# A change to a kernel

A Trainium2 kernel in raw Bass. Each change is traced through the code before it is run; then its result is given, and at the end why.

## The inputs

From the reference program:

~~~python
D_MODEL = 2048
BATCH = 1
SEQ = 256
DEPTH = 2
N_MIXERS = 2
N_HEADS = 16
HEAD_DIM = D_MODEL // N_HEADS
ATTN_WIDTH = N_HEADS * HEAD_DIM
MOBA_BLOCK = 256
MOBA_TOPK = 3
Q_CHUNK = 8
ROPE_THETA = 10000.0
CONV_WIDTH = D_MODEL
CONV_K = 31
RMS_EPS = 1e-6
LN_EPS = 1e-5
NEG = -1e30
N_ATTN_LAYERS = (DEPTH + 1) // 2
N_CONV_LAYERS = DEPTH // 2
kernel_name = "hybrid_moba_conformer_sandwich"
_drawn_inputs = setup_inputs
def setup_inputs(seed: int = 0) -> dict:
    key = jax.random.key(seed)
    ks = jax.random.split(key, 16)
    f32 = jnp.float32
    nrm = lambda k, shape, scale: jax.random.normal(k, shape, f32) * scale
    return {
        "x": nrm(ks[0], (BATCH, SEQ, D_MODEL), 1.0),
        "pre_norm_g": 1.0 + nrm(ks[1], (DEPTH, D_MODEL), 0.05),
        "post_norm_g": 1.0 + nrm(ks[2], (DEPTH, D_MODEL), 0.05),
        "attn_w_in": nrm(ks[3], (N_ATTN_LAYERS, D_MODEL, 4 * ATTN_WIDTH), D_MODEL ** -0.5),
        "attn_w_out": nrm(ks[4], (N_ATTN_LAYERS, ATTN_WIDTH, D_MODEL), ATTN_WIDTH ** -0.5),
        "conv_w_in": nrm(ks[5], (N_CONV_LAYERS, D_MODEL, 3 * CONV_WIDTH), D_MODEL ** -0.5),
        "conv_b_in": nrm(ks[6], (N_CONV_LAYERS, 2 * CONV_WIDTH), 0.02),
        "conv_w_dw": nrm(ks[7], (N_CONV_LAYERS, CONV_K, CONV_WIDTH), CONV_K ** -0.5),
        "conv_b_dw": nrm(ks[8], (N_CONV_LAYERS, CONV_WIDTH), 0.02),
        "conv_ln_g": 1.0 + nrm(ks[9], (N_CONV_LAYERS, CONV_WIDTH), 0.05),
        "conv_ln_b": nrm(ks[10], (N_CONV_LAYERS, CONV_WIDTH), 0.02),
        "conv_w_out": nrm(ks[11], (N_CONV_LAYERS, CONV_WIDTH, D_MODEL), CONV_WIDTH ** -0.5),
        "conv_b_out": nrm(ks[12], (N_CONV_LAYERS, D_MODEL), 0.02),
    }
def setup_inputs(seed=0):
    import zlib
    import numpy as np
    out = dict(_drawn_inputs(seed))
    spreads = {}
    factors = {'conv_b_in': 4.332, 'conv_ln_b': 4.847}
    for name, (base, spread) in spreads.items():
        noise = np.random.default_rng([zlib.crc32(name.encode()), seed]).standard_normal(out[name].shape)
        drawn = base * np.exp(spread * noise) if base else spread * noise
        out[name] = __import__('jax').numpy.asarray(drawn.astype(out[name].dtype))
    for name, factor in factors.items():
        out[name] = (out[name] * factor).astype(out[name].dtype)
    return out
~~~

## The kernel

This version passes the check below. Parts that the changes do not touch are left out, as marked.

~~~python
import numpy as np
from contextlib import ExitStack
import concourse.bass as bass
from concourse import mybir
P = 128
SEQ = 256
D = 2048
MT = SEQ // P
KT = D // P
NCOL = 512
SL_K = 2
SLICES = KT // SL_K
RING = 4
LOADS = 4
G = 4
NG = D // NCOL
HALF = 64
TAPS = 31
PAD = TAPS - 1
UW = PAD + SEQ
SCALE = float(P) ** -0.5
RMS_EPS = 1e-6
LN_EPS = 1e-5
S_QKVZ = 0
S_OUT0 = S_QKVZ + 4 * NG * SLICES
S_AG = S_OUT0 + NG * SLICES
S_Z = S_AG + 2 * NG * SLICES
S_OUT1 = S_Z + NG * SLICES
V_PRE0, V_PRE1, V_BA, V_BG, V_BDW, V_LNG, V_LNB = range(0, 7 * KT, KT)
NPRE = 2 * KT
NVEC = 5 * KT
ROOT_AT = 30
FINAL_AT = (28, 30)
ROWS_AT = (7, 9, 11, 26)
LEAD = 2
SPLIT_AFTER = ((0,), (1,), (2,), (3,), (4, 5), (6,), (7, 8), (9,))
SQUARES_AFTER = (1, 2, 3, 5)
STAGED = (4, 1)
OUT_PARTS = [slice(0, 128), slice(128, 384), slice(384, 768), slice(768, 1088), slice(1088, 1408)]
POOL_COLS = slice(OUT_PARTS[-1].stop, D)
DW_ROWS = TAPS * KT // 4
def build(nc, x, pre_g, post_g, w_in0, w_out0, w_in1, b_in, w_dw, b_dw, ln_g, ln_b, w_out1, b_out,
          rope_cos, rope_sin, identity, causal, out):
    f32, f32r = mybir.dt.float32, mybir.dt.float32r
    ALU, ACT, AX = mybir.AluOpType, mybir.ActivationFunctionType, mybir.AxisListType
    ctx = ExitStack()
    with ctx:
        def sem(name):
            return ctx.enter_context(nc.semaphore(name))
        arena = ctx.enter_context(nc.sbuf_tensor("arena", [P, 207 * 256], f32))
        KB = 1024
        base = nc.sbuf_base - 207 * KB
        def at(name, offset, shape, dt=f32):
            size = 4
            for n in shape[1:]:
                size *= n
            if dt == mybir.dt.bfloat16:
                size //= 2
            assert offset + size <= 207 * KB, name
            return nc.alloc_sbuf_tensor_at(name, shape, dt, offset=base + offset)
        raw = at("raw", 0, [P, LOADS, 4, NCOL])
        w_hi = at("w_hi", 32 * KB, [P, RING, SL_K, NCOL], f32r)
        w_lo = at("w_lo", 48 * KB, [P, RING, SL_K, NCOL], f32r)
        xrow = at("xrow", 64 * KB, [P, MT, D])
        A = 80 * KB
# ... lines 66 to 68 left out
        B = 112 * KB
# ... lines 70 to 73 left out
        y1 = at("y1", B, [P, MT, D])
        gpost1 = at("gpost1", B + 16 * KB, [P, D])
        bout = at("bout", B + 24 * KB, [P, D])
# ... lines 77 to 89 left out
        yg1 = at("yg1", A, [P, MT, D])
        vT_hi = at("vT_hi", Dr, [P, KT, SEQ], f32r)
        vT_lo = at("vT_lo", Dr + 16 * KB, [P, KT, SEQ], f32r)
        C = 176 * KB
# ... lines 94 to 98 left out
        junk1 = at("junk1", C + 16 * KB, [P, NCOL])
# ... lines 100 to 102 left out
        pre_rows = at("pre_rows", C + 2 * KB + 512, [NPRE, P])
        vec = at("vec", C + 20 * KB, [P, NPRE + NVEC])
        taps = at("taps", C + 20 * KB + 512, [P, TAPS * KT])
        cos_t = at("cos_t", C + 22 * KB + 512, [P, MT, P])
        sin_t = at("sin_t", C + 23 * KB + 512, [P, MT, P])
        ident = at("ident", C + 24 * KB + 512, [P, P])
        mask = at("mask", C + 25 * KB, [P, P])
        small = at("small", C + 25 * KB + 512, [P, 128])
        ident_b = at("ident_b", C + 26 * KB, [P, P], mybir.dt.bfloat16)
        mask_b = at("mask_b", C + 26 * KB + 256, [P, P], mybir.dt.bfloat16)
        idle = at("idle", C + 26 * KB + 512, [P, NCOL], mybir.dt.bfloat16)
        ssq = small[:, 2:10].rearrange("p (m n) -> p m n", m=MT)
        mean_sq = small[:, 10:12]
        mean_sum = small[:, 0:2]
        mean_part = small[:, 110:112]
        rms = [small[:, 12 + 2 * i:14 + 2 * i] for i in range(4)]
        row_max = small[:, 20:28].rearrange("p (h m) -> p h m", h=G)
        neg_max = small[:, 28:36].rearrange("p (h m) -> p h m", h=G)
        row_sum = small[:, 36:44].rearrange("p (h m) -> p h m", h=G)
        inv_sum = small[:, 44:52].rearrange("p (h m) -> p h m", h=G)
        bn = small[:, 52:100].rearrange("p (m n s) -> p m n s", m=MT, n=NG)
        mv = small[:, 100:104].rearrange("p (m s) -> p m s", m=MT)
        rstd = small[:, 104:106]
        var_eps = small[:, 106:108]
        m_half = small[:, 108:110]
        acc = ctx.enter_context(nc.psum_tensor("acc", [P, 2, MT, NCOL], f32))
        X = [ctx.enter_context(nc.psum_tensor(f"X{i}", [P, NCOL], f32)) for i in range(4)]
        raw_ready = [sem(f"raw_ready{i}") for i in range(LOADS)]
        hi_ready = [sem(f"hi_ready{i}") for i in range(RING)]
        lo_ready = [sem(f"lo_ready{i}") for i in range(RING)]
        w_used = [sem(f"w_used{i}") for i in range(RING)]
        rows_out = sem("rows_out")
        acc_read = sem("acc_read")
# ... lines 136 to 151 left out
        ssq_ready = sem("ssq_ready")
        ms_ready = sem("ms_ready")
        rms_ready = sem("rms_ready")
# ... lines 155 to 178 left out
        c_ready = sem("c_ready")
        bn_ready = sem("bn_ready")
        mv_ready = sem("mv_ready")
        var_ready = sem("var_ready")
        rstd_ready = sem("rstd_ready")
        norm_ready = sem("norm_ready")
        fT_done = sem("fT_done")
        silu_ready = sem("silu_ready")
        t_ready = sem("t_ready")
        vhi_ready, vlo_ready = sem("vhi_ready"), sem("vlo_ready")
        y_ready = sem("y_ready")
        yg_ready = sem("yg_ready")
        o_ready = sem("o_ready")
        row0_done = sem("row0_done")
        part_ready = sem("part_ready")
        scaled = sem("scaled")
        o_pool = sem("o_pool")
        stored = sem("stored")
        block = ctx.enter_context(nc.Block())
        def cols(w):
            return w.rearrange("(t p) n -> p t n", p=P)
        def rounds(first, it, per, s):
            return it * (per // RING) + (first + s) // RING + 1
        def loaded(first, it, per, s):
            n = it * (per // 2 // LOADS) + (first + s) // 2 // LOADS + 1
            if first == S_AG:
                return 16 * n + 16 * (n - S_AG // 2 // LOADS)
            return 16 * n + (16 * ((S_Z - S_AG) // 2 // LOADS) if first > S_AG else 0)
        def rd(t, slot):
            return t[:, slot].bitcast(f32)
        @block.sync
        def _(sp):
            def load(first, it, per, j, w, col):
                u = first // 2 + j
                slot = u % LOADS
                if first or not isinstance(it, int) or it or j >= LOADS:
                    for i in (0, 1):
                        sp.wait_ge(lo_ready[(2 * u + i) % RING],
                                   rounds(first - 2 * LOADS, it, per, 2 * j + i))
                kg = j % 4
                sp.dma_start(raw[:, slot], cols(w)[:, 4 * kg:4 * kg + 4, bass.ds(col, NCOL)]
                             ).then_inc(raw_ready[slot], 16)
            xv = x.rearrange("b (m p) n -> p (b m) n", p=P)
            c = slice(0, SEQ)
            sp.dma_start(xrow[:, :, c], xv[:, :, c]).then_inc(x0_in, 16)
            sp.dma_start(ident[:], identity).then_inc(ident_in, 16)
            wv = cols(w_in0[0])
            def half_load(n, half, done):
                k = 2 * SL_K * n + SL_K * half
                sp.dma_start(raw[:, n, half * SL_K:(half + 1) * SL_K], wv[:, k:k + SL_K, 0:NCOL]).then_inc(done, 16)
            half_load(0, 0, half_in[0])
            c = slice(SEQ, NCOL)
            sp.dma_start(xrow[:, :, c], xv[:, :, c]).then_inc(x_in[0], 16)
            half_load(0, 1, raw_ready[0])
            for n in range(1, NG):
                c = slice(n * NCOL, (n + 1) * NCOL)
                sp.dma_start(xrow[:, :, c], xv[:, :, c]).then_inc(x_in[n], 16)
                if n == 1:
                    half_load(1, 0, half_in[1])
# ... lines 238 to 240 left out
            for v, rows, src in ((V_BA, 2 * KT, b_in), (V_BDW, KT, b_dw), (V_LNG, KT, ln_g), (V_LNB, KT, ln_b)):
                sp.dma_start(vec_rows[v - NPRE:v - NPRE + rows, :], src.rearrange("l (t c) -> (l t) c", c=P)
                             ).then_inc(vec_in, 16)
            sp.dma_start(cos_t[:], rope_cos).then_inc(rope_in, 16)
            sp.dma_start(sin_t[:], rope_sin).then_inc(rope_in, 16)
            sp.dma_start(mask[:], causal).then_inc(rope_in, 16)
            sp.dma_start(dw_rows[:], w_dw[0].rearrange("k (t c) -> (k t) c", c=P)
                         .rearrange("(q r) c -> r q c", r=DW_ROWS)).then_inc(dw_in, 16)
# ... lines 249 to 253 left out
            for j in range(16):
                load(S_OUT0, 0, 32, j, w_out0[0], (j // 4) * NCOL)
                if j == 3:
                    sp.wait_ge(w_used[RING - 1], rounds(S_OUT0, 0, 0, -1))
                    sp.dma_start(gpost0[:], post_g[0:1].to_broadcast([P, D])).then_inc(gpost0_in, 16)
            with sp.Fori(0, NG) as i:
                for j in range(8):
                    u = S_AG // 2 + j
                    for r in (0, 1):
                        sp.wait_ge(lo_ready[(2 * u + r) % RING], rounds(S_AG - 2 * LOADS, i, 16, 2 * j + r))
                    kg = j % 4
                    for e in (0, 1):
                        sp.dma_start(raw[:, u % LOADS, :, e * SEQ:(e + 1) * SEQ],
                                     cols(w_in1[0])[:, 4 * kg:4 * kg + 4,
                                                    bass.ds(i * NCOL + (j // 4) * SEQ + e * D, SEQ)]
                                     ).then_inc(raw_ready[u % LOADS], 16)
            with sp.Fori(0, NG) as n:
                for j in range(4):
                    load(S_Z, n, 8, j, w_in1[0], n * NCOL + 2 * D)
            for j in range(16):
                load(S_OUT1, 0, 32, j, w_out1[0], (j // 4) * NCOL)
                if j == 5:
                    sp.wait_ge(fT_done, NG)
                    sp.dma_start(gpost1[:], post_g[1:2].to_broadcast([P, D])).then_inc(bcast1_in, 16)
                    sp.dma_start(bout[:], b_out[0:1].to_broadcast([P, D])).then_inc(bcast1_in, 16)
            ov = out.rearrange("b (m p) n -> p (b m) n", p=P)
            for n, c in enumerate(OUT_PARTS):
                sp.wait_ge(o_ready, n + 1)
                sp.dma_start(ov[:, :, c], xrow[:, :, c]).then_inc(stored, 16)
                if n in (2, 3):
                    sp.wait_ge(o_pool, n - 1)
                    sp.dma_start(ov[:, n - 2, POOL_COLS], xrow[:, n - 2, POOL_COLS]).then_inc(stored, 16)
            sp.wait_ge(stored, 16 * (len(OUT_PARTS) + MT))
        @block.tensor
        def _(pe):
            def slice_products(first, it, per, s, hi, lo, by_row=False):
                slot = s % RING
                par = ((first + s) // SLICES) % 2
                pe.wait_ge(lo_ready[slot], rounds(first, it, per, s))
                order = [(i, m) for i in range(SL_K) for m in range(MT)]
                if by_row:
                    order.sort(key=lambda im: im[1])
                for n, (i, m) in enumerate(order):
                    k = SL_K * (s % SLICES) + i
                    rows = slice(m * P, (m + 1) * P)
                    a = acc[:, par, m]
                    nc.tensor.matmul(a, hi[:, k, rows], w_hi[:, slot, i], start=(k == 0), stop=False)
                    nc.tensor.matmul(a, hi[:, k, rows], w_lo[:, slot, i], start=False, stop=False)
                    last = nc.tensor.matmul(a, lo[:, k, rows], w_hi[:, slot, i], start=False,
                                            stop=(k == KT - 1))
                    if by_row and n == SL_K - 1:
                        last.then_inc(row0_done, 1)
                last.then_inc(w_used[slot], 1)
            def pair_T(rows, bank, tile):
                for i in range(2):
                    for m in range(MT):
                        last = nc.tensor.transpose(bank[:, i * SEQ + m * P:i * SEQ + (m + 1) * P],
                                                   rows[:, m, (tile + i) * P:(tile + i + 1) * P], ident[:])
                return last
            def acc_free(b):
                o = b - 2
                if 0 <= o < 32:
                    pe.wait_ge(rows_out, o + 1)
                if 16 <= o < 20:
                    pe.wait_ge(acc_read, o - 15)
                if o >= 32:
                    pe.wait_ge(y_ready, MT * (o - 31))
            def input_T(layer, h):
                if layer == 0:
# ... lines 323 to 330 left out
                if h >= 4:
                    pe.wait_ge(xlo_ready, SLICES * layer + h - 3)
                pair_T(xrow, X[h % 4], 2 * h).then_inc(xT_done, 1)
            def staged_products(layer, first, h):
                slot = h % RING
# ... lines 336 to 341 left out
                for p, (xs, ws, needs) in enumerate(passes):
                    for which, count in needs:
                        pe.wait_ge(which, count)
                    for i in range(SL_K):
                        k = SL_K * h + i
                        for m in range(MT):
                            last = nc.tensor.matmul(acc[:, first // SLICES % 2, m], xs[:, k, m * P:(m + 1) * P],
                                                    ws[:, slot, i], start=(k == 0 and p == 0), stop=False)
                last.then_inc(w_used[slot], 1)
            def first_block(layer, first, per):
                for h in range(SLICES):
                    if h < STAGED[layer]:
                        staged_products(layer, first, h)
                    else:
                        pe.wait_ge(xlo_ready, SLICES * layer + h + 1)
                        slice_products(first, 0, per, h, xT_hi, xT_lo)
                    if h + 2 < SLICES:
                        input_T(layer, h + 2)
            def keep_clock(n):
                for _ in range(n):
                    nc.tensor.matmul(acc[:, 0, 0], idle[:, 0:P], idle[:], start=True, stop=True)
# ... lines 363 to 366 left out
            pe.wait_ge(pre_in, 16)
            nc.tensor.transpose(X[3][:, 0:NPRE], pre_rows[:], ident[0:NPRE, 0:NPRE]).then_inc(vec_T, 1)
            keep_clock(5)
            input_T(0, 1)
            first_block(0, S_QKVZ, 32)
            def scores(g, h):
                s = X[h]
                nc.tensor.matmul(s[:, P:2 * P], qT[:, h, P:SEQ], kT[:, h, 0:P], start=True, stop=True)
                diagonal = s[:].rearrange("p (i t k) -> p i t k", i=2, t=2)[:, :, 0]
                nc.tensor.matmul(diagonal, ident_b[:], mask_b[:].rearrange("p (i k) -> p i k", i=1)
                                 .to_broadcast([P, 2, P]), start=True, stop=False)
                nc.tensor.matmul(s[:, 0:P], qT[:, h, 0:P], kT[:, h, 0:P], start=False, stop=False)
                nc.tensor.matmul(s[:, 2 * P:3 * P], qT[:, h, P:SEQ], kT[:, h, P:SEQ], start=False, stop=True
                                 ).then_inc(s_done, 1)
            def probs_T(g, h):
                pe.wait_ge(p_ready, G * g + h + 1)
                for i in range(3):
                    last = nc.tensor.transpose(X[h][:, i * P:(i + 1) * P], probs[:, h, i * P:(i + 1) * P], ident[:])
                last.then_inc(pT_done, 1)
            def values(g):
                pe.wait_ge(pT_ready, G * (g + 1))
                pe.wait_ge(rows_out, 4 * g + 3)
                for h in range(G):
                    c = slice(h * P, (h + 1) * P)
                    nc.tensor.matmul(X[0][:, c], pT[:, h, 0:P], v_row[:, 0, c], start=True, stop=True)
                    nc.tensor.matmul(X[1][:, c], pT[:, h, P:2 * P], v_row[:, 0, c], start=True, stop=False)
                    last = nc.tensor.matmul(X[1][:, c], pT[:, h, 2 * P:3 * P], v_row[:, 1, c],
                                            start=False, stop=True)
                last.then_inc(pv_done, 1)
            def gated_T(g):
                pe.wait_ge(u_ready, g + 1)
                pair_T(u_row, X[2], 0)
                pair_T(u_row, X[3], 2).then_inc(uT_done, 1)
# ... lines 400 to 458 left out
            def conv_input_pair(h, buf, first):
                pe.wait_ge(rows_out, 20 + h + 1)
                if not first:
                    pe.wait_ge(sig_ready, h)
                pair_T(ag_row[:, buf], X[0], 0)
                pair_T(ag_row[:, buf], X[1], 2).then_inc(agT_done, 1)
# ... lines 465 to 479 left out
            def conv_rows(j):
                pe.wait_ge(conv_done, G * (j + 1))
                if j:
                    pe.wait_ge(c_ready, MT * j)
                else:
                    pe.wait_ge(sig_ready, 2 * NG)
                for m in range(MT):
                    for c in range(G):
                        last = nc.tensor.transpose(X[3 - 3 * m][:, c * P:(c + 1) * P],
                                                   cT[:, G * j + c, m * P:(m + 1) * P], ident[:])
                    last.then_inc(cR_done, 1)
            def final_T(n):
                pe.wait_ge(norm_ready, n + 1)
                pe.wait_ge(rows_out, 28 + n + 1)
                if n:
                    pe.wait_ge(silu_ready, n)
                    pe.wait_ge(t_ready, n)
                for b in range(2):
                    pair_T(c_row, X[b], 4 * n + 2 * b)
                    last = pair_T(z_row1, X[2 + b], 4 * n + 2 * b)
                last.then_inc(fT_done, 1)
            for s in range(4 * SLICES):
                if s % SLICES == 0:
                    acc_free(28 + s // SLICES)
                slice_products(S_Z, 0, 0, s, xT_hi, xT_lo)
                if s == 1:
                    conv_input_pair(2 * NG - 1, 1, False)
                if s in ROWS_AT:
                    conv_rows(ROWS_AT.index(s))
                if s in FINAL_AT:
                    final_T(FINAL_AT.index(s))
            for s in range(4 * SLICES):
                if s % SLICES == 0:
                    acc_free(32 + s // SLICES)
                if s < SLICES and s % 2 == 0:
                    pe.wait_ge(vlo_ready, s // 2 + 1)
                slice_products(S_OUT1, 0, 0, s, vT_hi, vT_lo, by_row=(s == 4 * SLICES - 1))
                if s in (0, 2):
                    final_T(2 + s // 2)
        @block.scalar
        def _(act):
            def high(first, it, per, s):
                u = first // 2 + s // 2
                slot = s % RING
                if isinstance(it, int) and first + it == 0 and s in (0, 2):
                    act.wait_ge(half_in[s // 2], 16)
                else:
                    act.wait_ge(raw_ready[u % LOADS], loaded(first, it, per, s))
                if first or not isinstance(it, int) or it or s >= RING:
                    act.wait_ge(w_used[slot], rounds(first - RING, it, per, s))
                half = s % 2
                nc.scalar.activation(w_hi[:, slot], raw[:, u % LOADS, 2 * half:2 * half + 2], ACT.Copy
                                     ).then_inc(hi_ready[slot], 1)
            def block_rows(first, it, per, s, dst, scale, func=ACT.Copy):
                act.wait_ge(w_used[RING - 1], rounds(first, it, per, s))
                par = ((first + s) // SLICES) % 2
                for m in range(MT):
                    last = nc.scalar.activation(dst[:, m], acc[:, par, m], func, scale=scale[:, m:m + 1])
                last.then_inc(rows_out, 1)
            def input_high(layer, n, vcol):
                act.wait_ge(xT_done, SLICES * layer + n + 1)
                for c in range(2):
                    t = 2 * n + c
                    last = nc.scalar.activation(
                        xT_hi[:, t], X[n % 4][:, c * SEQ:(c + 1) * SEQ], ACT.Copy,
                        scale=vec[:, vcol + t:vcol + t + 1])
                last.then_inc(xhi_ready, 1)
            def squares(junk, row, m, n, before):
                if before:
                    act.wait_ge(ssq_ready, before)
                nc.scalar.activation(junk, row, ACT.Square, accum_out=ssq[:, m, n:n + 1]).then_inc(ssq_ready, 1)
            act.dma_start(pre_rows[:], pre_g.rearrange("l (t c) -> (l t) c", c=P)).then_inc(pre_in, 16)
            act.wait_ge(vec_T, 1)
            nc.scalar.activation(vec[:, 0:NPRE], X[3][:, 0:NPRE], ACT.Copy).then_inc(vec_ready, 1)
            act.wait_ge(vec_ready, 1)
            def input_squares(junk, n, m, before):
                squares(junk, xrow[:, m, n * NCOL:(n + 1) * NCOL], m, n, before)
# ... lines 557 to 568 left out
            def heads_high(g):
                act.wait_ge(uT_done, g + 1)
                for b in range(2):
                    last = nc.scalar.activation(uT_hi[:, bass.ds(g * 4 + 2 * b, 2)], X[2 + b][:], ACT.Copy)
                last.then_inc(uhi_ready, 1)
            def group_end(s, g):
                if s == 3:
                    if not (isinstance(g, int) and g == 0):
                        act.wait_ge(u_ready, g)
                    block_rows(S_QKVZ, g, 32, 31, z_row, rms[0], ACT.Silu)
                if s == 7:
                    heads_high(g)
            def exponentials(g, h, first):
                if h == 0 and not first:
                    act.wait_ge(pT_done, G * g)
                act.wait_ge(negmax_ready, G * g + h + 1)
                for m in range(MT):
                    c = slice(0, P) if m == 0 else slice(P, 3 * P)
                    last = nc.scalar.activation(probs[:, h, c], X[h][:, c], ACT.Exp, bias=neg_max[:, h, m:m + 1],
                                                scale=SCALE, accum_out=row_sum[:, h, m:m + 1])
                last.then_inc(p_ready, 1)
            def group(g, first):
                for s in range(SLICES + LEAD if first else 0, 4 * SLICES):
# ... lines 592 to 594 left out
                    if s == 12 and first:
                        act.wait_ge(vec_T, 2)
                        nc.scalar.activation(vec[:, NPRE:NPRE + NVEC], X[1][:, 0:NVEC], ACT.Copy)
                        nc.scalar.activation(taps[:], X[0][:, 0:TAPS * KT], ACT.Copy).then_inc(vec_ready, 1)
                    if s == 11:
                        if first:
                            act.wait_ge(rms_ready, 1)
                        block_rows(S_QKVZ, g, 32, 7, q_row, rms[0])
                    if s == 18:
# ... lines 604 to 623 left out
            def out0_squares(n):
                for m in range(MT):
                    if n == NG - 1 and m == 0:
                        act.wait_ge(row0_done, 1)
                    else:
                        act.wait_ge(w_used[RING - 1], rounds(S_OUT0, 0, 0, 8 * n + 7))
                    squares(junk1[:], acc[:, n % 2, m], m, n, 8 + MT * n + m)
                act.wait_ge(ssq_ready, 8 + MT * (n + 1))
                act.sem_inc(rows_out, 1)
            for s in range(4 * SLICES):
# ... lines 634 to 661 left out
            def two_blocks(i, first):
                for s in range(SLICES + LEAD if first else 0, 2 * SLICES):
# ... lines 664 to 668 left out
                    if s == 11:
                        if first:
                            act.wait_ge(rms_ready, 3)
                        block_rows(S_AG, i, 16, 7, ag_row[:, 0], rms[2])
                    if s == 13:
# ... lines 674 to 694 left out
            def affine_silu(n):
                act.wait_ge(fT_done, n + 1)
                if n:
                    act.wait_ge(vlo_ready, n)
                for c in range(4):
                    t = 4 * n + c
                    last = nc.scalar.activation(t_buf[:, c], X[c // 2][:, (c % 2) * SEQ:(c % 2 + 1) * SEQ], ACT.Silu,
                                                scale=vec[:, V_LNG + t:V_LNG + t + 1],
                                                bias=vec[:, V_LNB + t:V_LNB + t + 1])
                last.then_inc(silu_ready, 1)
            def final_high(n):
                act.wait_ge(t_ready, n + 1)
                nc.scalar.activation(vT_hi[:, 4 * n:4 * n + 4], t_buf[:], ACT.Copy).then_inc(vhi_ready, 1)
            def out1_squares(n):
                for m in range(MT):
                    act.wait_ge(y_ready, MT * n + m + 1)
                    squares(junk1[:], y1[:, m, n * NCOL:(n + 1) * NCOL], m, n, 24 + MT * n + m)
            for s in range(4 * SLICES):
                high(S_OUT1, 0, 0, s)
                if s in (0, 2, 4, 6):
                    affine_silu(s // 2)
                if s in (1, 3, 5, 7):
                    final_high(s // 2)
                if s == 3:
                    block_rows(S_Z, 0, 0, 31, z_row1[:, :, 3 * NCOL:4 * NCOL], rms[2], ACT.Silu)
                if s % SLICES == 4 and s > SLICES:
                    out1_squares(s // SLICES - 1)
            out1_squares(NG - 1)
            act.wait_ge(yg_ready, MT * NG)
            act.wait_ge(rms_ready, 4)
            for m in range(MT):
                part = yg1[:, m, POOL_COLS]
                nc.scalar.activation(part, part, ACT.Copy, scale=rms[3][:, m:m + 1]).then_inc(scaled, 1)
        @block.vector
        def _(dve):
            def low(first, it, per, s):
                u = first // 2 + s // 2
                slot = s % RING
                half = s % 2
                dve.wait_ge(hi_ready[slot], rounds(first, it, per, s))
                nc.vector.tensor_tensor(w_lo[:, slot], raw[:, u % LOADS, 2 * half:2 * half + 2], rd(w_hi, slot),
                                        ALU.subtract).then_inc(lo_ready[slot], 1)
            def input_low(layer, n, vcol):
                dve.wait_ge(xhi_ready, SLICES * layer + n + 1)
                for c in range(2):
                    t = 2 * n + c
                    last = nc.vector.scalar_tensor_tensor(
                        out=xT_lo[:, t], in0=X[n % 4][:, c * SEQ:(c + 1) * SEQ],
                        scalar=vec[:, vcol + t:vcol + t + 1], in1=xT_hi[:, t].bitcast(f32),
                        op0=ALU.mult, op1=ALU.subtract)
                last.then_inc(xlo_ready, 1)
            def mean_square(first):
                nc.vector.tensor_scalar(mean_sq, first, 1.0 / D, RMS_EPS, ALU.mult, ALU.add).then_inc(ms_ready, 1)
            def mean_of_parts(ready, count):
                dve.wait_ge(ssq_ready, ready)
                nc.vector.reduce_sum(mean_sum, ssq, AX.X).then_inc(sum_ready, 1)
                dve.wait_ge(sum_ready, count)
                mean_square(mean_sum)
            for h in range(SLICES):
# ... lines 754 to 761 left out
            def gate_outputs(g):
                dve.wait_ge(pv_done, g + 1)
                dve.wait_ge(rows_out, 4 * (g + 1))
                dve.wait_ge(inv_ready, g + 1)
                for m in range(MT):
                    for h in range(G):
                        c = slice(h * P, (h + 1) * P)
                        last = nc.vector.scalar_tensor_tensor(
                            out=u_row[:, m, c], in0=X[m][:, c], scalar=inv_sum[:, h, m:m + 1], in1=z_row[:, m, c],
                            op0=ALU.mult, op1=ALU.mult)
                last.then_inc(u_ready, 1)
            def heads_low(g):
                dve.wait_ge(uhi_ready, g + 1)
                for b in range(2):
                    t = bass.ds(g * 4 + 2 * b, 2)
                    last = nc.vector.tensor_tensor(uT_lo[:, t], X[2 + b][:].rearrange("p (t r) -> p t r", t=2),
                                                   uT_hi[:, t].bitcast(f32), ALU.subtract)
                last.then_inc(ulo_ready, 1)
            def group_end(s, g):
                if s == 4:
                    gate_outputs(g)
                if s == 7:
                    heads_low(g)
            def maxima(g, h):
                dve.wait_ge(s_done, G * g + h + 1)
                nc.vector.reduce_max(row_max[:, h, 0:1], X[h][:, 0:P], AX.X)
                nc.vector.reduce_max(row_max[:, h, 1:2], X[h][:, P:3 * P], AX.X).then_inc(max_ready, 1)
                dve.wait_ge(max_ready, G * g + h + 1)
                nc.vector.tensor_scalar(neg_max[:, h], row_max[:, h], -SCALE, None, ALU.mult
                                        ).then_inc(negmax_ready, 1)
            def group(g, first):
                for s in range(SLICES + LEAD if first else 0, 4 * SLICES):
# ... lines 794 to 803 left out
                    if s == 31:
                        dve.wait_ge(p_ready, G * g + 4)
                        nc.vector.reciprocal(small[:, 44:52], small[:, 36:44]).then_inc(inv_ready, 1)
            group(0, True)
            with dve.Fori(1, NG) as g:
                group(g, False)
            def out0_rows(n, ms=(0, 1)):
                if n == 0:
                    dve.wait_ge(gpost0_in, 16)
                for m in ms:
                    dve.wait_ge(ssq_ready, 8 + MT * n + m + 1)
                    c = slice(n * NCOL, (n + 1) * NCOL)
                    last = nc.vector.tensor_tensor(y0[:, m, c], acc[:, n % 2, m], gpost0[:, c], ALU.mult)
                    if m == 1:
                        last.then_inc(acc_read, 1)
            for s in range(4 * SLICES):
                low(S_OUT0, 0, 0, s)
                group_end(s, NG - 1)
                if s % SLICES == 3 and s > SLICES:
                    out0_rows(s // SLICES - 1)
            def mean_but_last(ready, count):
                dve.wait_ge(ssq_ready, ready)
                nc.vector.reduce_sum(mean_sum, ssq[:, :, 0:NG - 1], AX.X).then_inc(sum_ready, 1)
                dve.wait_ge(sum_ready, count)
                nc.vector.tensor_scalar(mean_part, mean_sum, 1.0 / D, RMS_EPS, ALU.mult, ALU.add
                                        ).then_inc(part_ready, 1)
            def mean_with_last(ready, part):
                dve.wait_ge(ssq_ready, ready)
                dve.wait_ge(part_ready, part)
                nc.vector.scalar_tensor_tensor(out=mean_sq, in0=ssq[:, :, NG - 1], scalar=1.0 / D, in1=mean_part,
                                               op0=ALU.mult, op1=ALU.add).then_inc(ms_ready, 1)
            mean_but_last(14, 2)
            out0_rows(NG - 1, (0,))
            def residual(c, r, y, done):
                for m in range(MT):
                    last = nc.vector.scalar_tensor_tensor(
                        out=xrow[:, m, c], in0=y[:, m, c], scalar=rms[r][:, m:m + 1], in1=xrow[:, m, c],
                        op0=ALU.mult, op1=ALU.add)
                last.then_inc(done, 1)
            mean_with_last(16, 1)
            out0_rows(NG - 1, (1,))
            dve.wait_ge(rms_ready, 2)
            dve.wait_ge(acc_read, NG)
            residual(slice(0, SEQ), 1, y0, x1_ready)
# ... lines 848 to 870 left out
            with dve.Fori(0, SLICES) as h:
                dve.wait_ge(sig_ready, h + 1)
                pair = u_pad[:, bass.ds(h * 2, 2), PAD:UW]
                nc.vector.tensor_tensor(pair, pair, sig[:, bass.ds(h % 2, 1)].rearrange(
                    "p b c r -> p (b c) r"), ALU.mult).then_inc(gated, 1)
                dve.wait_ge(gated, h + 1)
                for k in range(TAPS):
# ... lines 878 to 886 left out
            dve.wait_ge(mv_ready, MT)
            nc.vector.tensor_scalar(var_eps, mv[:, :, 1], LN_EPS, None, ALU.add).then_inc(var_ready, 1)
            dve.wait_ge(rstd_ready, 1)
            for n in range(NG):
                for m in range(MT):
                    c = c_row[:, m, n * NCOL:(n + 1) * NCOL]
                    last = nc.vector.tensor_scalar(c, c, mv[:, m, 0:1], rstd[:, m:m + 1], ALU.subtract, ALU.mult)
                last.then_inc(norm_ready, 1)
            for n in range(NG):
                dve.wait_ge(silu_ready, n + 1)
                for b in range(2):
                    part = t_buf[:, 2 * b:2 * b + 2]
                    last = nc.vector.tensor_tensor(part, part, X[2 + b][:].rearrange("p (t r) -> p t r", t=2), ALU.mult)
                last.then_inc(t_ready, 1)
                dve.wait_ge(vhi_ready, n + 1)
                nc.vector.tensor_tensor(vT_lo[:, 4 * n:4 * n + 4], t_buf[:], vT_hi[:, 4 * n:4 * n + 4].bitcast(f32),
                                        ALU.subtract).then_inc(vlo_ready, 1)
            def out1_biased(n, m):
                if n == NG - 1 and m == 0:
                    dve.wait_ge(row0_done, 2)
                else:
                    dve.wait_ge(w_used[RING - 1], rounds(S_OUT1, 0, 0, 8 * n + 7))
                if n == 0:
                    dve.wait_ge(bcast1_in, 32)
                c = slice(n * NCOL, (n + 1) * NCOL)
                nc.vector.tensor_tensor(y1[:, m, c], acc[:, n % 2, m], bout[:, c], ALU.add).then_inc(y_ready, 1)
            def out1_gained(n, m):
                dve.wait_ge(y_ready, MT * n + m + 1)
                c = slice(n * NCOL, (n + 1) * NCOL)
                nc.vector.tensor_tensor(yg1[:, m, c], y1[:, m, c], gpost1[:, c], ALU.mult).then_inc(yg_ready, 1)
            for s in range(SLICES, 4 * SLICES):
                low(S_OUT1, 0, 0, s)
                if s % SLICES == 3:
                    for m in range(MT):
                        out1_biased(s // SLICES - 1, m)
                    for m in range(MT):
                        out1_gained(s // SLICES - 1, m)
            mean_but_last(30, 4)
            out1_biased(NG - 1, 0)
            out1_gained(NG - 1, 0)
            out1_biased(NG - 1, 1)
            mean_with_last(32, 2)
            out1_gained(NG - 1, 1)
            dve.wait_ge(rms_ready, 4)
            dve.wait_ge(yg_ready, MT * NG)
            for c in OUT_PARTS:
                residual(c, 3, yg1, o_ready)
        @block.gpsimd
        def _(pool):
            nc.gpsimd.memset(idle[:], 0.0).then_inc(const_set, 1)
            nc.gpsimd.memset(m_half, -0.5).then_inc(const_set, 1)
            pool.wait_ge(const_set, 2)
            def inverse_root(out_, in_, ready, count, done):
                pool.wait_ge(ready, count)
                nc.gpsimd.tensor_tensor(out_, in_, m_half, ALU.pow).then_inc(done, 1)
            inverse_root(rms[0], mean_sq, ms_ready, 1, rms_ready)
            pool.wait_ge(rope_in, 48)
            def rotate(row, block_no, steps):
                pool.wait_ge(rows_out, block_no)
                for m in range(MT):
                    v = row[:, m].rearrange("p (h d) -> p h d", h=G)
                    t = rope_t[:, m].rearrange("p (h d) -> p h d", h=G)
                    for a in range(2):
                        o = slice(a * HALF, (a + 1) * HALF)
                        w = slice((1 - a) * HALF, (2 - a) * HALF)
                        last = nc.gpsimd.tensor_tensor(
                            t[:, :, o], v[:, :, w], sin_t[:, m:m + 1, o].to_broadcast([P, G, HALF]), ALU.mult)
                last.then_inc(rope_step, 1)
                pool.wait_ge(rope_step, steps + 1)
                for m in range(MT):
                    v = row[:, m].rearrange("p (h d) -> p h d", h=G)
                    last = nc.gpsimd.tensor_tensor(v, v, cos_t[:, m:m + 1, :].to_broadcast([P, G, P]), ALU.mult)
                last.then_inc(rope_step, 1)
                pool.wait_ge(rope_step, steps + 2)
                last = nc.gpsimd.tensor_tensor(row[:], row[:], rope_t[:], ALU.add)
                last.then_inc(rope_step, 1)
            with pool.Fori(0, NG) as g:
                rotate(q_row, 4 * g + 1, 6 * g)
                rotate(k_row, 4 * g + 2, 6 * g + 3)
            def low(first, it, per, s):
                u = first // 2 + s // 2
                slot = s % RING
                half = s % 2
                pool.wait_ge(hi_ready[slot], rounds(first, it, per, s))
                nc.gpsimd.tensor_tensor(w_lo[:, slot], raw[:, u % LOADS, 2 * half:2 * half + 2], rd(w_hi, slot),
                                        ALU.subtract).then_inc(lo_ready[slot], 1)
            for s in range(RING - 1):
                low(S_AG, 0, 16, s)
            inverse_root(rms[1], mean_sq, ms_ready, 2, rms_ready)
            for s in range(RING - 1, 10):
                low(S_AG, 0, 16, s)
            inverse_root(rms[2], mean_sq, ms_ready, 3, rms_ready)
            for s in range(10, 2 * SLICES):
                low(S_AG, 0, 16, s)
            with pool.Fori(1, NG) as j:
                for s in range(2 * SLICES):
                    low(S_AG, j, 16, s)
            for s in range(4 * SLICES):
                if s == ROOT_AT:
                    inverse_root(rstd, var_eps, var_ready, 1, rstd_ready)
                low(S_Z, 0, 0, s)
            for s in range(SLICES):
                low(S_OUT1, 0, 0, s)
            inverse_root(rms[3], mean_sq, ms_ready, 4, rms_ready)
            for m in range(MT):
                pool.wait_ge(scaled, m + 1)
                c = xrow[:, m, POOL_COLS]
                nc.gpsimd.tensor_tensor(c, c, yg1[:, m, POOL_COLS], ALU.add).then_inc(o_pool, 1)
_ROPE_THETA = 10000.0
def kernel(x, pre_norm_g, post_norm_g, attn_w_in, attn_w_out, conv_w_in, conv_b_in, conv_w_dw, conv_b_dw,
           conv_ln_g, conv_ln_b, conv_w_out, conv_b_out):
    import concourse.bacc as bacc
    from concourse.bass_utils import run_bass_kernel_spmd
    inv_freq = (1.0 / (_ROPE_THETA ** (np.arange(HALF, dtype=np.float32) * 2.0 / P))).astype(np.float32)
    ang = np.arange(SEQ, dtype=np.float32)[:, None] * inv_freq[None, :]
    cos, sin = np.cos(ang), np.sin(ang)
    by_row = lambda a: np.ascontiguousarray(a.reshape(MT, P, P).transpose(1, 0, 2), np.float32)
    ins = dict(
        x=x, pre_g=pre_norm_g, post_g=post_norm_g, w_in0=attn_w_in, w_out0=attn_w_out, w_in1=conv_w_in,
        b_in=conv_b_in, w_dw=conv_w_dw, b_dw=conv_b_dw, ln_g=conv_ln_g, ln_b=conv_ln_b, w_out1=conv_w_out,
        b_out=conv_b_out,
        rope_cos=by_row(np.concatenate([cos, cos], 1)), rope_sin=by_row(np.concatenate([-sin, sin], 1)),
        identity=np.eye(P, dtype=np.float32), causal=np.triu(np.full((P, P), -1e30, np.float32), 1))
    nc = bacc.Bacc("TRN2", target_bir_lowering=False, num_devices=1)
    arrays, args = {}, {}
    for name, value in ins.items():
        a = np.ascontiguousarray(value)
        arrays[f"in_{name}"] = a
        args[name] = nc.dram_tensor(f"in_{name}", a.shape, mybir.dt.from_np(a.dtype), kind="ExternalInput").ap()
    args["out"] = nc.dram_tensor("out", (1, SEQ, D), mybir.dt.float32, kind="ExternalOutput").ap()
    build(nc, **args)
    r = run_bass_kernel_spmd(nc, [arrays], core_ids=[0])
    return r.results[0]["out"]
~~~

## The check

Each version is built for the chip and then run in the instruction-level simulator with its race detector on. The run must end, and the outputs must be finite and agree with the reference within bounds. A version can fail by a data race, a semaphore race, a deadlock, NaN or inf, wrong values, a read of memory that it has not written, or a refusal by the build. The simulator fills memory that was never written with NaN and refuses most reads of bytes that still belong to an earlier tile.

## Change 1, to the kernel above

~~~diff
--- before.py
+++ after.py
@@ -36,8 +36,9 @@
 SPLIT_AFTER = ((0,), (1,), (2,), (3,), (4, 5), (6,), (7, 8), (9,))
 SQUARES_AFTER = (1, 2, 3, 5)
 STAGED = (4, 1)
-OUT_PARTS = [slice(0, 128), slice(128, 384), slice(384, 768), slice(768, 1088), slice(1088, 1408)]
-POOL_COLS = slice(OUT_PARTS[-1].stop, D)
+OUT_PARTS = ([slice(c, c + NCOL) for c in range(0, D, NCOL)],
+             [slice(0, 768), slice(768, 1408), slice(1408, 1792), slice(1792, D)])
+HALVES = (slice(0, NCOL // 2), slice(NCOL // 2, NCOL))
 DW_ROWS = TAPS * KT // 4
 def build(nc, x, pre_g, post_g, w_in0, w_out0, w_in1, b_in, w_dw, b_dw, ln_g, ln_b, w_out1, b_out,
           rope_cos, rope_sin, identity, causal, out):
@@ -115,6 +116,8 @@
         mean_sq = small[:, 10:12]
         mean_sum = small[:, 0:2]
         mean_part = small[:, 110:112]
+        ssq_half = small[:, 112:114]
+        part_half = small[:, 114:115]
         rms = [small[:, 12 + 2 * i:14 + 2 * i] for i in range(4)]
         row_max = small[:, 20:28].rearrange("p (h m) -> p h m", h=G)
         neg_max = small[:, 28:36].rearrange("p (h m) -> p h m", h=G)
@@ -191,8 +194,8 @@
         o_ready = sem("o_ready")
         row0_done = sem("row0_done")
         part_ready = sem("part_ready")
-        scaled = sem("scaled")
-        o_pool = sem("o_pool")
+        half_done = sem("half_done")
+        half_part = sem("half_part")
         stored = sem("stored")
         block = ctx.enter_context(nc.Block())
         def cols(w):
@@ -277,13 +280,13 @@
                     sp.dma_start(gpost1[:], post_g[1:2].to_broadcast([P, D])).then_inc(bcast1_in, 16)
                     sp.dma_start(bout[:], b_out[0:1].to_broadcast([P, D])).then_inc(bcast1_in, 16)
             ov = out.rearrange("b (m p) n -> p (b m) n", p=P)
-            for n, c in enumerate(OUT_PARTS):
-                sp.wait_ge(o_ready, n + 1)
-                sp.dma_start(ov[:, :, c], xrow[:, :, c]).then_inc(stored, 16)
-                if n in (2, 3):
-                    sp.wait_ge(o_pool, n - 1)
-                    sp.dma_start(ov[:, n - 2, POOL_COLS], xrow[:, n - 2, POOL_COLS]).then_inc(stored, 16)
-            sp.wait_ge(stored, 16 * (len(OUT_PARTS) + MT))
+            n = 0
+            for m in range(MT):
+                for c in OUT_PARTS[m]:
+                    n += 1
+                    sp.wait_ge(o_ready, n)
+                    sp.dma_start(ov[:, m, c], xrow[:, m, c]).then_inc(stored, 16)
+            sp.wait_ge(stored, 16 * n)
         @block.tensor
         def _(pe):
             def slice_products(first, it, per, s, hi, lo, by_row=False):
@@ -513,9 +516,26 @@
                     acc_free(32 + s // SLICES)
                 if s < SLICES and s % 2 == 0:
                     pe.wait_ge(vlo_ready, s // 2 + 1)
-                slice_products(S_OUT1, 0, 0, s, vT_hi, vT_lo, by_row=(s == 4 * SLICES - 1))
+                if s < 4 * SLICES - RING:
+                    slice_products(S_OUT1, 0, 0, s, vT_hi, vT_lo)
                 if s in (0, 2):
                     final_T(2 + s // 2)
+            def last_products(m, c):
+                for s in range(4 * SLICES - RING, 4 * SLICES):
+                    slot = s % RING
+                    pe.wait_ge(lo_ready[slot], rounds(S_OUT1, 0, 0, s))
+                    for i in range(SL_K):
+                        k = SL_K * (s % SLICES) + i
+                        rows = slice(m * P, (m + 1) * P)
+                        a = acc[:, 1, m, c]
+                        nc.tensor.matmul(a, vT_hi[:, k, rows], w_hi[:, slot, i, c], start=False, stop=False)
+                        nc.tensor.matmul(a, vT_hi[:, k, rows], w_lo[:, slot, i, c], start=False, stop=False)
+                        last = nc.tensor.matmul(a, vT_lo[:, k, rows], w_hi[:, slot, i, c], start=False,
+                                                stop=(k == KT - 1 and c.stop == NCOL))
+                return last
+            last_products(0, slice(0, NCOL)).then_inc(row0_done, 1)
+            for c in HALVES:
+                last_products(1, c).then_inc(half_done, 1)
         @block.scalar
         def _(act):
             def high(first, it, per, s):
@@ -719,12 +739,15 @@
                     block_rows(S_Z, 0, 0, 31, z_row1[:, :, 3 * NCOL:4 * NCOL], rms[2], ACT.Silu)
                 if s % SLICES == 4 and s > SLICES:
                     out1_squares(s // SLICES - 1)
-            out1_squares(NG - 1)
-            act.wait_ge(yg_ready, MT * NG)
-            act.wait_ge(rms_ready, 4)
-            for m in range(MT):
-                part = yg1[:, m, POOL_COLS]
-                nc.scalar.activation(part, part, ACT.Copy, scale=rms[3][:, m:m + 1]).then_inc(scaled, 1)
+            last_col = (NG - 1) * NCOL
+            act.wait_ge(y_ready, MT * (NG - 1) + 1)
+            squares(junk1[:], y1[:, 0, last_col:D], 0, NG - 1, 30)
+            for j in range(2):
+                act.wait_ge(y_ready, MT * (NG - 1) + 2 + j)
+                act.wait_ge(ssq_ready, 31 + j)
+                c = slice(last_col + HALVES[j].start, last_col + HALVES[j].stop)
+                nc.scalar.activation(junk1[:, 0:NCOL // 2], y1[:, 1, c], ACT.Square, accum_out=ssq_half[:, j:j + 1]
+                                     ).then_inc(ssq_ready, 1)
         @block.vector
         def _(dve):
             def low(first, it, per, s):
@@ -902,7 +925,7 @@
                 nc.vector.tensor_tensor(vT_lo[:, 4 * n:4 * n + 4], t_buf[:], vT_hi[:, 4 * n:4 * n + 4].bitcast(f32),
                                         ALU.subtract).then_inc(vlo_ready, 1)
             def out1_biased(n, m):
-                if n == NG - 1 and m == 0:
+                if n == NG - 1:
                     dve.wait_ge(row0_done, 2)
                 else:
                     dve.wait_ge(w_used[RING - 1], rounds(S_OUT1, 0, 0, 8 * n + 7))
@@ -924,13 +947,44 @@
             mean_but_last(30, 4)
             out1_biased(NG - 1, 0)
             out1_gained(NG - 1, 0)
-            out1_biased(NG - 1, 1)
-            mean_with_last(32, 2)
-            out1_gained(NG - 1, 1)
+            def last_biased(j):
+                dve.wait_ge(half_done, j + 1)
+                h = HALVES[j]
+                c = slice((NG - 1) * NCOL + h.start, (NG - 1) * NCOL + h.stop)
+                nc.vector.tensor_tensor(y1[:, 1, c], acc[:, 1, 1, h], bout[:, c], ALU.add).then_inc(y_ready, 1)
+            def last_gained(j):
+                dve.wait_ge(y_ready, MT * (NG - 1) + 2 + j)
+                h = HALVES[j]
+                c = slice((NG - 1) * NCOL + h.start, (NG - 1) * NCOL + h.stop)
+                nc.vector.tensor_tensor(yg1[:, 1, c], y1[:, 1, c], gpost1[:, c], ALU.mult).then_inc(yg_ready, 1)
+            def last_residual(m, c):
+                nc.vector.scalar_tensor_tensor(
+                    out=xrow[:, m, c], in0=yg1[:, m, c], scalar=rms[3][:, m:m + 1], in1=xrow[:, m, c],
+                    op0=ALU.mult, op1=ALU.add).then_inc(o_ready, 1)
+            dve.wait_ge(ssq_ready, 31)
+            dve.wait_ge(part_ready, 2)
+            nc.vector.scalar_tensor_tensor(out=mean_sq[:, 0:1], in0=ssq[:, 0, NG - 1:NG], scalar=1.0 / D,
+                                           in1=mean_part[:, 0:1], op0=ALU.mult, op1=ALU.add).then_inc(ms_ready, 1)
+            last_biased(0)
+            last_gained(0)
             dve.wait_ge(rms_ready, 4)
-            dve.wait_ge(yg_ready, MT * NG)
-            for c in OUT_PARTS:
-                residual(c, 3, yg1, o_ready)
+            dve.wait_ge(yg_ready, MT * (NG - 1) + 1)
+            for c in OUT_PARTS[0][0:3]:
+                last_residual(0, c)
+            dve.wait_ge(ssq_ready, 32)
+            nc.vector.scalar_tensor_tensor(out=part_half, in0=ssq_half[:, 0:1], scalar=1.0 / D,
+                                           in1=mean_part[:, 1:2], op0=ALU.mult, op1=ALU.add).then_inc(half_part, 1)
+            last_biased(1)
+            last_residual(0, OUT_PARTS[0][3])
+            last_gained(1)
+            dve.wait_ge(ssq_ready, 33)
+            dve.wait_ge(half_part, 1)
+            nc.vector.scalar_tensor_tensor(out=mean_sq[:, 1:2], in0=ssq_half[:, 1:2], scalar=1.0 / D,
+                                           in1=part_half, op0=ALU.mult, op1=ALU.add).then_inc(ms_ready, 1)
+            dve.wait_ge(rms_ready, 5)
+            dve.wait_ge(yg_ready, MT * NG + 1)
+            for c in OUT_PARTS[1]:
+                last_residual(1, c)
         @block.gpsimd
         def _(pool):
             nc.gpsimd.memset(idle[:], 0.0).then_inc(const_set, 1)
@@ -987,11 +1041,10 @@
                 low(S_Z, 0, 0, s)
             for s in range(SLICES):
                 low(S_OUT1, 0, 0, s)
-            inverse_root(rms[3], mean_sq, ms_ready, 4, rms_ready)
             for m in range(MT):
-                pool.wait_ge(scaled, m + 1)
-                c = xrow[:, m, POOL_COLS]
-                nc.gpsimd.tensor_tensor(c, c, yg1[:, m, POOL_COLS], ALU.add).then_inc(o_pool, 1)
+                pool.wait_ge(ms_ready, 4 + m)
+                nc.gpsimd.tensor_tensor(rms[3][:, m:m + 1], mean_sq[:, m:m + 1], m_half[:, m:m + 1], ALU.pow
+                                        ).then_inc(rms_ready, 1)
 _ROPE_THETA = 10000.0
 def kernel(x, pre_norm_g, post_norm_g, attn_w_in, attn_w_out, conv_w_in, conv_b_in, conv_w_dw, conv_b_dw,
            conv_ln_g, conv_ln_b, conv_w_out, conv_b_out):
~~~

### Trace

1. The diff, hunk by hunk.
 - Constants: `OUT_PARTS` becomes two lists, one per row tile. `POOL_COLS` goes and `HALVES` is (0:256, 256:512).
 - `small`: `ssq_half` takes columns 112:114 and `part_half` takes 114:115.
 - Semaphores: `half_done` and `half_part` replace `scaled` and `o_pool`.
 - Sync: eight stores, each after `o_ready` n.
 - Tensor: `S_OUT1` slices 28 to 31 move into `last_products(m, c)`, which writes `acc[:, 1, m, c]` and increments `row0_done` once and `half_done` twice.
 - Scalar: the last block's squares become one full row and two halves. The scaling of pool columns goes.
 - Vector: `out1_biased` for n = 3 waits on `row0_done` only. `last_biased`, `last_gained`, `last_residual` and the split mean computations are new.
 - Pool: the root of `rms[3]` is taken per column, and the final adds go.

2. Stores. The lists cover 0:512, 512:1024, 1024:1536, 1536:2048 for m = 0, and 0:768, 768:1408, 1408:1792, 1792:2048 for m = 1, so all of D for both. The vector queue increments `o_ready` three times, then once for `OUT_PARTS[0][3]`, then four times: 8 in all, in the order in which sync counts them. The last wait is 16 * 8 = 128, and eight DMAs give 128. Every store has its own completed producer.

3. Does dropping the `w_used` increments for slices 28 to 31 strand a waiter? `high(S_OUT1, 0, 0, s)` waits for the use of slice s - 4. For s = 28 the value is (252 + 28)//4 + 1 = 71, given by slice 24. For s = 31 it is slice 27. Both stay in `slice_products`, since 24 to 27 are below 28. `out1_biased` for n = 2 waits for slice 23. For n = 3 it no longer uses `w_used`. No printed waiter is left without its increment.

4. Weights in `last_products`. S_OUT1 = 256, so s = 28 waits `lo_ready[0]` at 284//4 + 1 = 72 and s = 31 waits `lo_ready[3]` at 287//4 + 1 = 72. The vector loop runs `low` for 28 to 31 before `out1_biased(NG - 1, 0)`, so that wait ends. The slots are not refilled later, as `high` stops at 31, so reading them three times is safe. k runs from 2 * 4 = 8 to 15, following 0 to 7 from slices 24 to 27.

5. Bank and accumulation bits. Block 35 has parity 1, which agrees with `acc[:, 1, m]`. `acc_free(35)` gives o = 33 and waits `y_ready` 4, when block 33's two rows have been read. Slice 24 has k = 0 with `start=True` for all 512 columns of each bank, so the bits are set, and the `start=False` half products add in their own columns. The first half never has `stop=True`. By the Trainium skill's PSUM page last_mm acts as flag 0 and hardware allows a synchronised read of a partial sum, so on the chip that alone changes no value.

6. Row 0. `last_products(0, slice(0, NCOL)).then_inc(row0_done, 1)` takes the semaphore from the 1 of the output layer 0 to 2, and the vector engine waits 2. Meanwhile the tensor queue writes `acc[:, 1, 1]`. Each [P, 512] fp32 tile is 2048 bytes, one whole bank, so `acc[:, 1, 0]` and `acc[:, 1, 1]` are different banks. That overlap is clean.

7. Row 1. Is the first half's read apart from the second half's writes? The tensor queue runs
 `for c in HALVES: last_products(1, c).then_inc(half_done, 1)`.
 After c = 0:256, `half_done` becomes 1. Nothing then stops the queue: the waits inside the second call are `lo_ready` at 72, already met. It issues 4 * 2 * 3 = 24 matmuls into `acc[:, 1, 1, 256:512]`. The vector engine, at `dve.wait_ge(half_done, 1)`, goes on to `tensor_tensor(y1[:, 1, c], acc[:, 1, 1, h], bout[:, c], ALU.add)` with h = 0:256. The columns are disjoint, but both lie in the 2 KiB bank of `acc[:, 1, 1]`, on all 128 partitions and so in all four quadrants.

8. Could another wait separate them? A tensor-side wait on `y_ready` 8 would be required between the halves, and `last_products` holds none. From the vector side, `last_biased(0)` waits for `half_done` 1 and not 2. Before it come the waits `ssq_ready` 31 and `part_ready` 2. `ssq_ready` 31 comes from the row 0 square, which does not depend on `half_done` 2. The second half takes 24 matmuls of 256 columns, a few microseconds, while the chain from row 0 started earlier, during the first half. The read is therefore likely to fall inside the writes, and no order forbids it. The Trainium skill's PSUM page says a TensorE write beside a VectorE read in one bank and quadrant raises PSUM_COLLISION, disjoint columns included, with wrong data for the reader. This is a bank conflict that nothing orders.

9. The remaining counts. `y_ready`: 6 after n = 2, 7 for (3, 0), 8 and 9 for the halves; scalar waits 7, 8, 9. `ssq_ready`: 30, then 31, 32, 33, each increment preceded by a wait for the one before, so `junk1` is also ordered. `yg_ready`: 7 for (3, 0), 8, 9; vector waits 7 before row 0's residuals and 9 before row 1's. All agree.

10. Means and roots. `mean_but_last(30, 4)` writes `mean_part` and raises `part_ready` to 2, waited before its columns are read. `ssq[:, 0, 3]` is ready at 31, `ssq_half[:, 0]` at 32 and `ssq_half[:, 1]` at 33. `part_half` is guarded by `half_part` 1. `ms_ready` goes to 4 then 5, pool waits 4 + m, and `rms_ready` reaches 4 then 5 as the vector engine waits. The vector engine writes column 1 of `mean_sq` only after its wait for `rms_ready` 4, so after Pool has read `mean_sq[:, 0:1]`; the bytes differ too. The sum row 1 uses is partial plus both halves over D plus eps, which is right. No cycle appears: scalar j = 0 needs `y_ready` 8, issued before the vector wait for 32.

11. Operands. Columns 112 to 114 lie within the 128 of `small` and no printed view uses them; they are written before they are read. Pool touches only SBUF, and the new vector instructions have at most one PSUM input. `half_done` 2 puts the last read after all matmuls.

12. Weighing. Values, counts and liveness all hold. The fault found is step 7: tensor writes and a vector read in one PSUM bank with no order between them. The forecast is a failure reported as a bank conflict in `acc[:, 1, 1]`; the doubt left is whether disjoint columns of one bank are reported.

Verdict before the run: it fails with a data race (chance of passing: 27 in 100).

### Result

The version failed with a data race.

~~~text
PsumBankConflict: PSUM bank conflict (core 0): DVE READ(acc) and the earlier PE WRITE(acc) both use PSUM bank 3, partitions 0-31, and nothing orders them: the earlier instruction is PE instruction #3969 and engine DVE is only synchronized with PE instructions through #3965.
Prior Instruction I-3638 :  PE Matmult out=[dt.float32@acc_set+1792:[[2048, 128], [1, 256]]] in=[dt.float32r@w_hi_50_set+768:[[4096, 128], [1, 256]], dt.float32r@vT_hi_76_set+2432:[[4096, 128], [1, 128]]] start_tensor_calc=False stop_tensor_calc=False tile_size=(128, 128) tile_position=(0, 0) 
Current Instruction I-6370 : DVE TensorTensor wait:S[half_done]>=1 out=[dt.float32@y1_60_set+3584:[[4096, 128], [1, 256]]] in=[dt.float32@acc_set+1536:[[2048, 128], [1, 256]], dt.float32@bout_62_set+1536:[[2048, 128], [1, 256]]] op=AluOpType.add  update:S[y_ready]++1
~~~

## Trying a fix

Steps 7 and 8 found this fault. Bank 3 is `acc[:, 1, 1]`; PE #3969 writes its columns 256 to 511 while DVE, synchronized only through #3965 by `half_done` 1, reads columns 0 to 255. The second half needs its own bank from slice 24 onward; `X[0]` is idle, whereas a `y_ready` wait would end the overlap.

~~~diff
--- before.py
+++ after.py
@@ -131,4 +131,5 @@
         acc = ctx.enter_context(nc.psum_tensor("acc", [P, 2, MT, NCOL], f32))
         X = [ctx.enter_context(nc.psum_tensor(f"X{i}", [P, NCOL], f32)) for i in range(4)]
+        row1_halves = (acc[:, 1, 1, HALVES[0]], X[0][:, HALVES[1]])
         raw_ready = [sem(f"raw_ready{i}") for i in range(LOADS)]
         hi_ready = [sem(f"hi_ready{i}") for i in range(RING)]
@@ -300,9 +301,13 @@
                     k = SL_K * (s % SLICES) + i
                     rows = slice(m * P, (m + 1) * P)
-                    a = acc[:, par, m]
-                    nc.tensor.matmul(a, hi[:, k, rows], w_hi[:, slot, i], start=(k == 0), stop=False)
-                    nc.tensor.matmul(a, hi[:, k, rows], w_lo[:, slot, i], start=False, stop=False)
-                    last = nc.tensor.matmul(a, lo[:, k, rows], w_hi[:, slot, i], start=False,
-                                            stop=(k == KT - 1))
+                    if first == S_OUT1 and s >= 3 * SLICES and m == 1:
+                        parts = list(zip(row1_halves, HALVES))
+                    else:
+                        parts = [(acc[:, par, m], slice(0, NCOL))]
+                    for a, c in parts:
+                        nc.tensor.matmul(a, hi[:, k, rows], w_hi[:, slot, i, c], start=(k == 0), stop=False)
+                        nc.tensor.matmul(a, hi[:, k, rows], w_lo[:, slot, i, c], start=False, stop=False)
+                        last = nc.tensor.matmul(a, lo[:, k, rows], w_hi[:, slot, i, c], start=False,
+                                                stop=(k == KT - 1))
                     if by_row and n == SL_K - 1:
                         last.then_inc(row0_done, 1)
@@ -528,9 +533,9 @@
                         k = SL_K * (s % SLICES) + i
                         rows = slice(m * P, (m + 1) * P)
-                        a = acc[:, 1, m, c]
+                        a = acc[:, 1, 0] if m == 0 else row1_halves[HALVES.index(c)]
                         nc.tensor.matmul(a, vT_hi[:, k, rows], w_hi[:, slot, i, c], start=False, stop=False)
                         nc.tensor.matmul(a, vT_hi[:, k, rows], w_lo[:, slot, i, c], start=False, stop=False)
                         last = nc.tensor.matmul(a, vT_lo[:, k, rows], w_hi[:, slot, i, c], start=False,
-                                                stop=(k == KT - 1 and c.stop == NCOL))
+                                                stop=(k == KT - 1))
                 return last
             last_products(0, slice(0, NCOL)).then_inc(row0_done, 1)
@@ -952,5 +957,5 @@
                 h = HALVES[j]
                 c = slice((NG - 1) * NCOL + h.start, (NG - 1) * NCOL + h.stop)
-                nc.vector.tensor_tensor(y1[:, 1, c], acc[:, 1, 1, h], bout[:, c], ALU.add).then_inc(y_ready, 1)
+                nc.vector.tensor_tensor(y1[:, 1, c], row1_halves[j], bout[:, c], ALU.add).then_inc(y_ready, 1)
             def last_gained(j):
                 dve.wait_ge(y_ready, MT * (NG - 1) + 2 + j)
~~~

The first half stays in `acc[:, 1, 1]` and the second accumulates in `X[0]` from its own `start=True`, so the early read and the later writes use different banks. The new risk is reuse of `X[0]`: its last read precedes `silu_ready` 4, then `vlo_ready` 4, which the tensor queue awaits at slice 6. Both groups now close with `stop=True`, and all semaphore counts stay. A fault hidden behind the first is the main remaining doubt. Chance of passing: 88 in 100.

The patched version passed the check.

The run confirms that separate banks remove the conflict and that the use of `X[0]` is ordered and its values agree; the patched version was not run on a chip. The patch cures the fault and keeps the overlap of the first half's read with the second half's matmuls. It gives up one more bank, and row 1 of slices 24 to 27 takes 48 matmuls in place of 24.

## Why change 1 failed

The deciding rule is that two engines are kept apart by PSUM bank and quadrant, not by address; it is in the message and in the Trainium skill's PSUM page. Before the change, row 1 was read only after `w_used` of slice 31, with all its products done, and row 0 lay in another bank. Where the accesses overlap on a chip, that page gives PSUM_COLLISION and mostly wrong reader data.

The trace in hindsight. Steps 7 and 8 decided it, and both hold. Recounted: 4 * 2 * 3 = 24 matmuls, `lo_ready` 72, `w_used` 71 for s = 28, eight stores giving 128, and `y_ready` and `yg_ready` ending at 9. The failing result settles the doubt in step 12: the checker reports disjoint columns of one bank. Step 6 took the first `row0_done` increment from the layer 0 output, whose call lies in left-out lines. The patched version passed with the waits of steps 9 and 10 unchanged.

To carry over. When a change lets VectorE or ScalarE access part of a matmul output early, check whether TensorE can still write the same PSUM bank and quadrant after the increment with no wait for that access; disjoint columns do not separate them.
